# Transformer block with differential attention, pooling and a grouped 32-expert MoE

A Trainium2 kernel in Tile, and a series of changes to it. Each change is traced through the code, then its result is given.

The kernel normalises and projects the 512 tokens, runs pooling and attention branches, merges them, and adds the result to the residual held in `acc`, two tiles of tag `S`. After the second norm it routes each token and gathers tokens into 64 slots per expert with one-hot matrices `P`, one group of four experts at a time. The experts run two at a time over sixteen pairs: gate and up matmuls, `ffn_h`, a transpose in `ffn_hT`, `half_down` (`quarter_down` in the last pair), and a one-hot scatter back into `acc`; `run_overflow` handles blocks beyond the 64 slots in a device loop. Weight pieces stream through 22 slots of tag `S`, 2 KB work tiles through 8 slots of tag `T`, and all matmul results through 8 PSUM banks. Tile generates the semaphores and gives out slots and banks.

## The inputs

The reference program's inputs, by name, type and shape:

~~~text
x: float32 [1, 512, 1024]
norm1_g: float32 [1, 1024]
w_in: float32 [1, 1024, 4096]
pool_w: float32 [1, 4, 128, 128]
pool_scale: float32 [1, 512]
w_pool_up: float32 [1, 512, 1024]
q_norm_g: float32 [1, 64]
k_norm_g: float32 [1, 64]
lambda_q1: float32 [1, 64]
lambda_k1: float32 [1, 64]
lambda_q2: float32 [1, 64]
lambda_k2: float32 [1, 64]
subln_g: float32 [1, 128]
w_attn_up: float32 [1, 512, 1024]
w_out: float32 [1, 1024, 1024]
norm2_g: float32 [1, 1024]
w_router_group: float32 [1, 1024, 4]
b_router_group: float32 [1, 4]
w_router_expert: float32 [1, 1024, 32]
b_router_expert: float32 [1, 32]
w_expert_gate: float32 [1, 32, 1024, 512]
w_expert_up: float32 [1, 32, 1024, 512]
w_expert_down: float32 [1, 32, 512, 1024]
~~~

## The kernel

This version passes the check below. Parts that the changes do not touch are left out, as marked.

~~~python
import math
from contextlib import ExitStack
import concourse.bass as bass
import concourse.tile as tile
from concourse import mybir
from concourse.bass import ds
from concourse._compat import with_exitstack
F32 = mybir.dt.float32
F32R = mybir.dt.float32r
BF16 = mybir.dt.bfloat16
F16 = mybir.dt.float16
I32 = mybir.dt.int32
U32 = mybir.dt.uint32
AF = mybir.ActivationFunctionType
OP = mybir.AluOpType
AX = mybir.AxisListType
ET = mybir.EngineType
SEQ, D = 512, 1024
NT, ND = SEQ // 128, D // 128
H, HD = 4, 64
POOL_W = (2, 4, 8, 16)
OFF_POOL, OFF_Q, OFF_K, OFF_V, OFF_GP, OFF_GA = 0, 512, 1024, 1536, 2048, 3072
NG, EPG, NE = 4, 8, 32
DE = 512
CAP = 64
NOV = 16
EPS = 1e-6
LAM_INIT = 0.8 - 0.6 * math.exp(-0.3 * 0)
NEG = -1.0e30
HN_SCALE = 2.0 ** 10
W_SCALE = 2.0 ** 14
NBIG = 22
NSM = 8
WARM = 12
LEAD = 6
OUT_ORDER = ((0, 0), (1, 0), (0, 1), (2, 0), (1, 1), (3, 0), (2, 1), (3, 1))
STG = 2
PF = (6, 4, 3, 4)
P_OVER = 6
HOLD = 2
@with_exitstack
def hybrid_block_kernel(
    ctx: ExitStack,
    tc: tile.TileContext,
    x: bass.AP,
    norm1_g: bass.AP,
    w_in: bass.AP,
    pool_w: bass.AP,
    pool_scale: bass.AP,
    w_pool_up: bass.AP,
    q_norm_g: bass.AP,
    k_norm_g: bass.AP,
    lambda_q1: bass.AP,
    lambda_k1: bass.AP,
    lambda_q2: bass.AP,
    lambda_k2: bass.AP,
    subln_g: bass.AP,
    w_attn_up: bass.AP,
    w_out: bass.AP,
    norm2_g: bass.AP,
    w_rg: bass.AP,
    b_rg: bass.AP,
    w_re: bass.AP,
    b_re: bass.AP,
    w_gate: bass.AP,
# ... lines 66 to 68 left out
):
# ... lines 70 to 74 left out
    const = ctx.enter_context(tc.tile_pool(name="const", bufs=1))
    tiny = ctx.enter_context(tc.tile_pool(name="tiny", bufs=3))
    big = ctx.enter_context(tc.tile_pool(name="big", bufs=NBIG))
    sm = ctx.enter_context(tc.tile_pool(name="sm", bufs=NSM))
    psum = ctx.enter_context(tc.tile_pool(name="psum", bufs=8, space=bass.MemoryType.PSUM))
    ctx.enter_context(tc.manual_schedule())
    names = iter(range(10 ** 6))
    def S(shape, dt=F32, name="s"):
        return big.tile(shape, dt, tag="S", name=f"{name}{next(names)}")
    def T(name="t"):
        return sm.tile([128, 512], F32, tag="T", name=f"{name}{next(names)}")
    def T_half(name):
        return sm.tile([128, 1024], F16, tag="T", name=f"{name}{next(names)}")
    def bank(name="b", shape=(128, 512)):
        return psum.tile(list(shape), F32, tag="B", name=f"{name}{next(names)}")
    def small(shape, tag, dt=F32, bufs=3):
        return tiny.tile(shape, dt, tag=tag, name=f"{tag}{next(names)}", bufs=bufs)
    mm = nc.tensor.matmul
    tt = nc.vector.tensor_tensor
    ts = nc.vector.tensor_scalar
    stt = nc.vector.scalar_tensor_tensor
    def f(ap):
        return ap.bitcast(F32)
    xt = [S([128, 2, D], name="x") for _ in range(2)]
    def x_tile(t):
        return xt[t // 2][:, t % 2, :]
    def load_x(t):
        nc.sync.dma_start(x_tile(t), x_rows[t * 128:(t + 1) * 128, :])
    def bcast(ap, n):
        return bass.AP(tensor=ap.tensor, offset=ap.offset, ap=[[0, 128], [1, n]])
    pieces = []
    for c0 in (OFF_Q, OFF_K, OFF_V, OFF_POOL, OFF_GP, OFF_GP + 512, OFF_GA):
# ... lines 107 to 109 left out
    N_GEMM = len(pieces)
# ... lines 111 to 113 left out
    def stage_to(n):
        while n_loaded[0] < min(n, len(pieces)):
            i = n_loaded[0]
            w, k0, c0 = pieces[i]
            st = S([128, 4, 512], name="w")
            nc.sync.dma_start(st, w[k0 * 128:(k0 + 4) * 128, c0:c0 + 512].rearrange("(k p) c -> p k c", p=128))
            staged[i] = st
            n_loaded[0] += 1
    def split_to(n):
        while n_split[0] < min(n, 4 * len(pieces)):
# ... lines 124 to 127 left out
            src, hi, lo = staged[i][:, c, :], ready[i][0][:, c, :], ready[i][1][:, c, :]
            if pieces[i][0] is w_in:
                g = g1c[:, pieces[i][1] + c:pieces[i][1] + c + 1]
                nc.scalar.mul(hi, src, g)
                stt(lo, src, g, f(hi), op0=OP.mult, op1=OP.subtract)
            else:
                nc.scalar.copy(hi, src)
                tt(lo, src, f(hi), op=OP.subtract)
            if c == 3:
# ... lines 137 to 139 left out
    g1c = const.tile([128, ND], F32, name="g1c")
    load_x(0)
    load_x(1)
    nc.sync.dma_start(g1c, bass.AP(tensor=norm1_g.tensor, offset=norm1_g.offset, ap=[[1, 128], [128, ND]]))
    stage_to(1)
    for t in range(2, NT):
        load_x(t)
    stage_to(2)
    jp = const.tile([128, 128], F32, name="jp")
    nc.gpsimd.iota(jp, pattern=[[1, 128]], base=0, channel_multiplier=-1, allow_small_or_imprecise_dtypes=True)
    ident = const.tile([128, 128], F32, name="ident")
    ts(ident, jp, 0.0, None, op0=OP.is_equal)
    ident_h = const.tile([128, 128], F16, name="ident_h")
    mhalf = const.tile([128, 8], F32, name="mhalf")
    nc.gpsimd.memset(mhalf, -0.5)
    def rsqrt(r, ms):
        nc.gpsimd.tensor_tensor(r, ms, mhalf[:, :ms.shape[-1]], op=OP.pow)
    qk_g = const.tile([128, 2], F32, name="qk_g")
    lam_v = T("lam_v")[:, :4 * HD].rearrange("p (i d) -> p i d", i=4)
    cols = const.tile([128, 8], F32, name="cols")
    wgrp = T("wgrp")[:, :512].rearrange("p (g d) -> p g d", g=4)
    wr = const.tile([128, ND, NG + NE], F32, name="wr")
    br = const.tile([128, NG + NE], F32, name="br")
    for i, g in enumerate((q_norm_g, k_norm_g)):
        for m in range(2):
            nc.sync.dma_start(qk_g[m * 64:(m + 1) * 64, i:i + 1],
                              bass.AP(tensor=g.tensor, offset=g.offset, ap=[[1, 64], [1, 1]]))
    stage_to(4)
    for i, v in enumerate((lambda_q1, lambda_k1, lambda_q2, lambda_k2)):
        nc.sync.dma_start(lam_v[:, i, :], bcast(v, HD))
    nc.sync.dma_start(cols[:, 0:4], bass.AP(tensor=pool_scale.tensor, offset=pool_scale.offset,
# ... lines 171 to 175 left out
    g2c = const.tile([128, ND], F32, name="g2c")
    g2p = const.tile([128, ND], F32, name="g2p")
    nc.sync.dma_start(g2p, bass.AP(tensor=norm2_g.tensor, offset=norm2_g.offset, ap=[[ND, 128], [1, ND]]))
    nc.sync.dma_start(g2c, bass.AP(tensor=norm2_g.tensor, offset=norm2_g.offset, ap=[[1, 128], [128, ND]]))
    nc.sync.dma_start(br[:, :NG], bcast(b_rg, NG))
    nc.sync.dma_start(br[:, NG:], bcast(b_re, NE))
    bias4 = S([128, H, SEQ], name="bias")
    rc = const.tile([128, 16], F32, name="rc")
    neglam = const.tile([128, 1], F32, name="neglam")
# ... lines 185 to 190 left out
    def late_consts():
        for h in range(H):
            ts(bias4[:, h, :], dist, -(2.0 ** (-8.0 * (h + 1) / H)), None, op0=OP.mult)
        nc.vector.reciprocal(rc, rc)
        nc.vector.tensor_copy(ident_h, ident)
        ts(g2c, g2c, 1.0 / HN_SCALE, None, op0=OP.mult)
        ts(g2p, g2p, 1.0 / HN_SCALE, None, op0=OP.mult)
        tt(wr, wr, g2c[:, :, None].to_broadcast([128, ND, NG + NE]), op=OP.mult)
        ts(qk_g[:, 0:1], qk_g[:, 0:1], HD ** -0.5, None, op0=OP.mult)
        ts(cols[:, 4:5], cols[:, 4:5], 1.0 - LAM_INIT, None, op0=OP.mult)
        lsum = const.tile([128, 2], F32, name="lsum")
# ... lines 202 to 208 left out
    rst = const.tile([128, NT], F32, name="rst")
    def h_norm(t):
        xn = S([128, 2, D], name="xn")
        ss = small([128, 1], "ss")
        nc.scalar.activation(xn[:, 1, :], x_tile(t), AF.Square, accum_out=ss)
        ms = small([128, 1], "ms")
        ts(ms, ss, 1.0 / D, EPS, op0=OP.mult, op1=OP.add)
        rsqrt(rst[:, t:t + 1], ms)
        nc.vector.tensor_scalar(xn[:, 0, :], x_tile(t), rst[:, t:t + 1], None, op0=OP.mult)
        return xn
    def h_transpose(t, xn):
        for half in range(2):
            p = bank("tx", (128, 4, 128))
            for j in range(4):
                c = half * 4 + j
                nc.tensor.transpose(p[:, j, :], xn[:, 0, c * 128:(c + 1) * 128], ident)
            hi, lo = hT[half]
            s = slice(t * 128, (t + 1) * 128)
            nc.scalar.copy(hi[:, :, s], p)
            tt(lo[:, :, s], p, f(hi[:, :, s]), op=OP.subtract)
    def tok_unit(b, i, kh, t, src, first, last, mid=None):
        whi, wlo = ready[i]
        ahi, alo = src[kh]
        s = slice(t * 128, (t + 1) * 128)
        for k in range(4):
            mm(b, ahi[:, k, s], whi[:, k, :], start=first and k == 0, stop=False)
            mm(b, ahi[:, k, s], wlo[:, k, :], start=False, stop=False)
            mm(b, alo[:, k, s], whi[:, k, :], start=False, stop=last and k == 3)
            if k == 1 and mid:
                mid()
    def ch_unit(b, i, blk, src, first, last):
        whi, wlo = ready[i]
        ahi, alo = src
        s = slice(blk * 128, (blk + 1) * 128)
        for k in range(4):
            mm(b, whi[:, k, s], ahi[:, k, :], start=first and k == 0, stop=False)
            mm(b, whi[:, k, s], alo[:, k, :], start=False, stop=False)
            mm(b, wlo[:, k, s], ahi[:, k, :], start=False, stop=last and k == 3)
    qkT = {}
    def qk_norm(b):
        qs = T("qs")
        sq = T("sq")
        nc.scalar.activation(sq[:, :512], b, AF.Square)
        nc.scalar.copy(qs[:, :512], b)
        ms = small([128, 8], "ms8")
        nc.vector.tensor_reduce(ms, sq[:, :512].rearrange("p (a b) -> p a b", b=HD), axis=AX.X, op=OP.add)
        ts(ms, ms, 1.0 / HD, EPS, op0=OP.mult, op1=OP.add)
        r = small([128, 8], "r8")
        rsqrt(r, ms)
        q3 = qs[:, :512].rearrange("p (a b) -> p a b", b=HD)
        tt(q3, q3, r[:, :, None].to_broadcast([128, 8, HD]), op=OP.mult)
        return qs
    def qk_transpose(qs, which, t):
        p = bank("tq", (128, 4, 128))
        for h in range(H):
            nc.tensor.transpose(p[:, h, :], qs[:, h * 128:(h + 1) * 128], ident)
        if t == 0:
            qkT[which] = S([128, H, SEQ], name="qkT")
        dst = qkT[which]
        nc.scalar.mul(dst[:, :, t * 128:(t + 1) * 128], p, qk_g[:, which:which + 1])
    oT = []
    def attention():
# ... lines 271 to 294 left out
        def combine(c):
            i, h = divmod(c, H)
            n = (i + 1) * 128
            ssum = st["s", i]
            p0, p1 = st.pop(("p", c))
            r = small([128, 1], "r1")
            nc.vector.reciprocal(r, ssum[:, h, 1:2])
            cf = small([128, 1], "cf")
            stt(cf, r, neglam, ssum[:, h, 0:1], op0=OP.mult, op1=OP.mult)
            stt(p0[:, :n], p1[:, :n], cf, p0[:, :n], op0=OP.mult, op1=OP.add)
            st["a", c] = p0
        def transpose_a(c):
            i, h = divmod(c, H)
            a = st.pop(("a", c))
            b = bank("ta", (128, 4, 128))
            for j in range(i + 1):
                nc.tensor.transpose(b[:, j, :], a[:, j * 128:(j + 1) * 128], ident)
            aT = T("aT")
            nc.scalar.copy(aT[:, :(i + 1) * 128], b[:, :i + 1, :].rearrange("p a b -> p (a b)"))
            st["aT", c] = aT
        def av(c):
            i, h = divmod(c, H)
            if h == 0:
                st["o", i] = bank("o", (128, H, 128))
            aT = st.pop(("aT", c))
            for j in range(i + 1):
                mm(st["o", i][:, h, :], aT[:, j * 128:(j + 1) * 128], vv[:, j, h * 128:(h + 1) * 128],
                   start=j == 0, stop=j == i)
# ... lines 323 to 338 left out
        def o_transpose(i):
            if i == 0:
                oT.extend((S([128, H, SEQ], F32R, name="oTh"), S([128, H, SEQ], F32R, name="oTl")))
            on = st.pop(("on", i))
            b = bank("to", (128, H, 128))
            for h in range(H):
                nc.tensor.transpose(b[:, h, :], on[:, h * 128:(h + 1) * 128], ident)
            s = slice(i * 128, (i + 1) * 128)
            nc.scalar.mul(oT[0][:, :, s], b, cols[:, 4:5])
            stt(oT[1][:, :, s], b, cols[:, 4:5], f(oT[0][:, :, s]), op0=OP.mult, op1=OP.subtract)
# ... lines 349 to 364 left out
    def pool_group(g, b):
        w = POOL_W[g]
        PAD = 16
# ... lines 368 to 391 left out
    def tick():
        unit_no[0] += 1
        u = unit_no[0]
        split_to(u + LEAD + max(0, u - 4 * N_GEMM))
        due = [x for x in tasks if x[0] <= u]
        for x in due:
            tasks.remove(x)
        for x in due:
            x[1]()
    def after(n, fn):
        tasks.append((unit_no[0] + n, fn))
# ... lines 403 to 421 left out
    split_to(8)
    def qk_done(b, which, t):
        qs = qk_norm(b)
        after(4, lambda: qk_transpose(qs, which, t))
# ... lines 426 to 437 left out
    def att_step():
        for _ in att:
            after(2, att_step)
            break
# ... lines 442 to 450 left out
    def ch_group(i0, src2, evac):
        bs = [bank("g") for _ in range(4)]
        for kh in range(len(src2)):
            i = i0 + kh
            for blk in range(4):
                ch_unit(bs[blk], i, blk, src2[kh], kh == 0, kh == len(src2) - 1)
                if kh == len(src2) - 1:
                    evac(blk, bs[blk])
                tick()
    def evac_u(g, b):
        gen = pool_group(g, b)
        next(gen)
        after(2, lambda: next(gen))
        after(4, lambda: next(gen))
    ch_group(6, hT, evac_u)
    gate_raw = {}
    def evac_gate(n):
        gate_raw[n] = S([128, 4, SEQ], name="gate")
        def go(blk, b):
            nc.scalar.copy(gate_raw[n][:, blk, :], b)
        return go
# ... lines 472 to 474 left out
    def sigmoid(n):
        for blk in range(4):
            nc.scalar.activation(gate_raw[n][:, blk, :], gate_raw[n][:, blk, :], AF.Sigmoid)
    merged = {}
    def evac_pool(n):
        def go(blk, b):
            tt(gate_raw[n][:, blk, :], b, gate_raw[n][:, blk, :], op=OP.mult)
        return go
    def evac_attn(n):
        def go(blk, b):
            if blk == 0:
                merged[n] = (S([128, 4, SEQ], F32R, name="mh"), S([128, 4, SEQ], F32R, name="ml"))
            m = T("m")[:, :SEQ]
            tt(m, b, gate_raw[2 + n][:, blk, :], op=OP.mult)
            tt(m, m, gate_raw[n][:, blk, :], op=OP.add)
            hi, lo = merged[n]
            nc.scalar.copy(hi[:, blk, :], m)
            tt(lo[:, blk, :], m, f(hi[:, blk, :]), op=OP.subtract)
        return go
# ... lines 494 to 502 left out
    def evac_ga1(blk, b):
        nc.scalar.activation(gate_raw[3][:, blk, :], b, AF.Sigmoid)
# ... lines 505 to 507 left out
    def acc_t(t):
        return acc[t // 2][:, t % 2, :]
    for t in range(2):
        nc.sync.dma_start(acc[t], x_rows[t * 256:(t + 1) * 256, :].rearrange("(t p) d -> p t d", p=128))
# ... lines 512 to 514 left out
    for e in range(0, NE, 2):
        for w in "guq" if e == NE - 2 else "gud":
            for part in range(4 if w == "q" else 2):
                for par in range(2):
                    order.append((w, e + par, part))
    e_next = [0]
    def expert_ap(w, e, half):
        e = ds(e, 1) if isinstance(e, int) else e
        if w == "q":
            return w_down[e].rearrange("e (p j) n -> p (e j) n", j=4)[:, :, 256 * half:256 * (half + 1)]
        if w == "d":
            return w_down[e].rearrange("e (p j) n -> p (e j) n", j=4)[:, 2 * half:2 * half + 2, :]
        src = w_gate if w == "g" else w_up
        return src[e].rearrange("e (p j) n -> p (e j) n", j=8)[:, 4 * half:4 * half + 4, :]
    def prefetch(n):
        for _ in range(n):
            if e_next[0] < len(order):
                key = order[e_next[0]]
                e_next[0] += 1
                st = S({"d": [128, 2, 1024], "q": [128, 4, 256]}.get(key[0], [128, 4, 512]), name="e")
                nc.sync.dma_start(st, expert_ap(*key))
                ew[key] = st
    hn = []
    iota_g = const.tile([128, NG], F32, name="iota_g")
    nc.gpsimd.iota(iota_g, pattern=[[-1, NG]], base=NG, channel_multiplier=0, allow_small_or_imprecise_dtypes=True)
    iota_u = const.tile([128, NE], F32, name="iota_u")
    nc.gpsimd.iota(iota_u, pattern=[[1, NE]], base=0, channel_multiplier=0, allow_small_or_imprecise_dtypes=True)
    slot1 = const.tile([128, CAP], F32, name="slot1")
    nc.gpsimd.iota(slot1, pattern=[[1, CAP]], base=1, channel_multiplier=0, allow_small_or_imprecise_dtypes=True)
    ones_b = const.tile([128, 128], BF16, name="ones_b")
    nc.gpsimd.memset(ones_b, 1.0)
    tri = const.tile([128, 128], BF16, name="tri")
    ts(tri, jp, 0.0, None, op0=OP.is_gt)
    A_b = const.tile([128, NT, NE], BF16, name="A_b")
    R1 = const.tile([128, NT, NE], F32, name="R1")
    Wst = const.tile([128, NT, NE, 3], F16, name="Wst")
    tok_id = const.tile([128, NT], F32, name="tok_id")
    nc.gpsimd.iota(tok_id, pattern=[[128, NT]], base=1, channel_multiplier=1, allow_small_or_imprecise_dtypes=True)
    nc.gpsimd.tensor_copy(Wst[:, :, :, 2], tok_id[:, :, None].to_broadcast([128, NT, NE]))
    tok_row = const.tile([128, SEQ], F32, name="tok_row")
    nc.gpsimd.iota(tok_row, pattern=[[1, SEQ]], base=1, channel_multiplier=0, allow_small_or_imprecise_dtypes=True)
    sel = {}
    first = {}
    def x2_half(t, hf, b):
        a = acc_t(t)[:, hf * 512:(hf + 1) * 512]
        tt(a, b, a, op=OP.add)
        if hf == 0:
            sel[t] = {"ss": small([128, 2], "ss2", bufs=4)}
        nc.scalar.activation(T("sq2")[:, :512], a, AF.Square, accum_out=sel[t]["ss"][:, hf:hf + 1])
    def x2_rstd(t):
        ss = sel[t]["ss"]
        ms = small([128, 1], "ms")
        tt(ms, ss[:, 0:1], ss[:, 1:2], op=OP.add)
        ts(ms, ms, HN_SCALE ** -2 / D, HN_SCALE ** -2 * EPS, op0=OP.mult, op1=OP.add)
        sel[t]["r"] = small([128, 1], "r2", bufs=4)
        rsqrt(sel[t]["r"], ms)
    def hn_split(t):
        hn_hi(t)
        hn_lo(t, 0, ND)
    def hn_parts(t):
        return (z[:, t] for z in hn)
    def x2_cols(t):
        return acc_t(t).rearrange("p (q j) -> p j q", j=ND)
    def hn_hi(t):
        if t == 0:
            hn.extend(S([128, NT, ND, 128], F16, name="hn") for _ in range(2))
        hi, _ = hn_parts(t)
        nc.scalar.mul(hi, x2_cols(t), sel[t]["r"])
    def hn_lo(t, j0, j1):
        hi, lo = hn_parts(t)
        stt(lo[:, j0:j1], x2_cols(t)[:, j0:j1], sel[t]["r"], hi[:, j0:j1], op0=OP.mult, op1=OP.subtract)
    def rt_transpose(t, hf):
        sel[t]["T", hf] = T("xgT")[:, :512].rearrange("p (j q) -> p j q", j=4)
        p = bank("th", (128, 4, 128))
        for j in range(4):
            c = hf * 4 + j
            nc.tensor.transpose(p[:, j, :], acc_t(t)[:, c * 128:(c + 1) * 128], ident)
        nc.scalar.copy(sel[t]["T", hf], p)
    def rt_logits(t, *halves):
        if t in (0, NT - 1) and 0 in halves:
            first["lg", t] = bank("lg", (128, NT, 128))
        q = sel[t]
        q["lg"] = first["lg", NT - 1 if t == NT - 1 else 0][:, t]
        for hf in halves:
            for j in range(4 * hf, 4 * hf + 4):
                mm(q["lg"][:, :NG + NE], q["T", hf][:, j % 4, :], wr[:, j, :], start=j == 0, stop=j == ND - 1)
    def select_ops(t):
        q = sel[t]
# ... lines 603 to 605 left out
        mg = small([128, 1], "mg", bufs=4)
        nc.vector.tensor_reduce(mg, lg[:, :NG], axis=AX.X, op=OP.max)
        yield
        cand = small([128, NG], "cand")
        best = small([128, 1], "best")
        stt(cand, lg[:, :NG], mg, iota_g, op0=OP.is_equal, op1=OP.mult)
        yield
        nc.vector.tensor_reduce(best, cand, axis=AX.X, op=OP.max)
        yield
        pen = small([128, NG], "pen")
# ... lines 616 to 622 left out
        top = small([128, 8], "top", bufs=4)
        nc.vector.max(top, le)
        yield
        idx = small([128, 8], "idx", U32)
        nc.vector.max_index(idx, top, le)
        yield
        idf = small([128, 2], "idf", bufs=4)
        nc.vector.tensor_copy(idf, idx[:, 0:2])
        yield
        o1 = small([128, NE], "o1", bufs=4)
# ... lines 633 to 637 left out
    def rt_select(*tiles):
        gens = [select_ops(t) for t in tiles]
        while gens:
            for g in list(gens):
                try:
                    next(g)
                except StopIteration:
                    gens.remove(g)
    def rt_rank(t):
        rk = sel[t]["lg"][:, 64:64 + NE]
        for s in range(t):
            mm(rk, ones_b, A_b[:, s, :], start=s == 0, stop=False)
        mm(rk, tri, A_b[:, t, :], start=t == 0, stop=True)
        stt(R1[:, t, :], rk, 1.0, A_b[:, t, :], op0=OP.add, op1=OP.mult)
    def rt_weights(t):
# ... lines 653 to 662 left out
        rs = small([128, 2], "rs")
        nc.vector.reciprocal(rs, sums)
        pp = small([128, 2], "pp")
        ps = small([128, 1], "ps")
        ts(pp, pv, rs[:, 1:2], None, op0=OP.mult)
        tt(ps, pp[:, 0:1], pp[:, 1:2], op=OP.add)
        rp = small([128, 1], "rp")
        nc.vector.reciprocal(rp, ps)
        ts(pp, pp, rs[:, 0:1], rp, op0=OP.mult, op1=OP.mult)
        wt = small([128, NE], "wt")
# ... lines 673 to 675 left out
        stt(wt, o2, W_SCALE, wt, op0=OP.mult, op1=OP.add)
        nc.vector.tensor_copy(Wst[:, t, :, 0], wt)
        tt(Wst[:, t, :, 1], wt, Wst[:, t, :, 0], op=OP.subtract)
    def ranked(t):
        rt_rank(t)
        prep_P(0, t, t + 1, first)
    def gather_first(t, ks=(0, 1)):
        gather(P_of(first), 4 * CAP, t, t + 1, first, ks)
    def out_proj():
        i = N_GEMM
        bs = [bank("wo") for _ in range(NT)]
        prefetch(PF[0])
        for kq in range(2):
            for t in range(NT):
# ... lines 690 to 693 left out
                tick()
        prefetch(PF[1])
        last = NT - 1
        bs = {}
        mid = None
        for n, (t, kq) in enumerate(OUT_ORDER):
            if kq == 0:
                bs[t] = bank("wo")
            tok_unit(bs[t], i + 2 + kq, kq, t, merged, kq == 0, kq == 1, mid)
            mid = None
# ... lines 704 to 714 left out
                rt_logits(last, 0)
            tick()
        prefetch(PF[2])
        assert not tasks, tasks
        gather_first(0, (0,))
        rt_transpose(last, 1)
        gather_first(0, (1,))
        rt_logits(last, 1)
        hn_hi(last)
        ranked(last - 1)
        gather_first(1)
        gather_first(last - 1, (0,))
        rt_select(last)
        rt_rank(last)
        gather_first(last - 1, (1,))
        prep_P(0, last, last + 1, first)
        hn_lo(last, 0, 4)
        hn_lo(last, 4, 8)
        prefetch(PF[3])
        gather_first(last)
        groups[0] = first
        for t in range(NT):
            rt_weights(t)
    def make_P(P, col, sl):
        ne, n_slot = P.shape[1:]
        tt(P, sl[:, None, :].to_broadcast([128, ne, n_slot]), col[:, :, None].to_broadcast([128, ne, n_slot]),
           op=OP.is_equal)
    def gather(P, n, t0, t1, st, ks=(0, 1), part=None):
        per = 512 // n
        if t0 == 0 and 0 in ks and part in (None, 0):
            st["x"] = S([128, ND, n], name="xT")
        which = range(ND // per) if part is None else range(2 * part, 2 * part + 2)
        if t0 == 0 and 0 in ks:
            st.setdefault("b", {}).update({i: bank("xg", (128, per, n)) for i in which})
        for k in ks:
            for i in which:
                b = st["b"][i]
                for t in range(t0, t1):
                    for j in range(per):
                        mm(b[:, j, :], hn[k][:, t, i * per + j, :], P(t),
                           start=t + k + j == 0, stop=t == NT - 1 and k == 1 and j == per - 1)
                if t1 == NT and k == 1:
                    jj = slice(i * per, (i + 1) * per)
                    tt(st["x"][:, jj, :], b, g2p[:, jj, None].to_broadcast([128, per, n]), op=OP.mult)
        return st["x"]
    def slot_info(P, e):
        bw = bank("ws")
        for t in range(NT):
            mm(bw[:, :6], P(t), Wst[:, t, e:e + 2, :].rearrange("p e k -> p (e k)"), start=t == 0, stop=t == NT - 1)
        ws = small([128, 6], "ws", bufs=4)
        nc.vector.tensor_copy(ws, bw[:, :6])
        wv = small([128, 1], "wv", bufs=4)
        for par in range(2):
            r = slice(par * CAP, (par + 1) * CAP)
            ts(wv[r], ws[r, 3 * par:3 * par + 1], ws[r, 3 * par + 1:3 * par + 2], 1.0 / W_SCALE, op0=OP.add,
               op1=OP.mult)
        return ws, wv
    def scatter_mat(ws):
        PT = T("PT")[:, :SEQ].bitcast(F32R)
        ts(PT, tok_row, ws[:, 2:3], None, op0=OP.is_equal)
        return PT
    def ffn_in(b, xs, w, half):
        for k in range(4):
            j = half * 4 + k
            for par in range(len(xs)):
                s = slice(par * CAP, (par + 1) * CAP)
                mm(b[s, :], xs[par][:, j, :], w[par][:, k, :], start=j == 0, stop=j == 7)
    def ffn_h(bg_, bu, np_):
        sg = T("sg")[:, :512]
        nc.scalar.activation(sg[:np_], bg_[:np_], AF.Silu)
        h = T("h")[:, :512].rearrange("p (j q) -> p j q", j=4)
        tt(h[:np_], bu[:np_].rearrange("p (q j) -> p j q", j=4), sg[:np_].rearrange("p (q j) -> p j q", j=4),
           op=OP.mult)
        return h
    def ffn_hT(h, np_, copy):
        b = bank("ht", (128, 4, 128))
        for j in range(4):
            nc.tensor.transpose(b[:, j, :np_], h[:np_, j, :], ident[:np_, :np_])
        hTt = T("hT")[:, :512].rearrange("p (j q) -> p j q", j=4)
        copy(hTt[:, :, :np_], b[:, :, :np_])
        return hTt
    def quarter_down(hTt, wv, w, q, np_, yhl=None, by=None):
        split = len(w) == 2 and isinstance(w[0], list)
        n = len(w[0]) if split else len(w)
        y = (bank("y") if by is None else by)[:, :256]
        for j in range(4):
            for par in range(n):
                s = slice(par * CAP, (par + 1) * CAP)
                r = w[j // 2][par][:, j % 2, q * 256:(q + 1) * 256] if split else w[par][:, j, :]
                mm(y[s, :], hTt[:, j, s], r, start=j == 0, stop=j == 3)
        if yhl is None:
            yhl = T("yq")[:, :512].bitcast(F32R).rearrange("p (k c) -> p k c", k=2)
        nc.scalar.mul(yhl[:np_, 0], y[:np_], wv[:np_])
        stt(yhl[:np_, 1], y[:np_], wv[:np_], f(yhl[:np_, 0]), op0=OP.mult, op1=OP.subtract)
        return yhl
    def quarter_scatter(PT, q, yhl, np_, store, bs=None):
        cs = slice(q * 256, (q + 1) * 256)
        for tp in range(NT // 2):
            b = (bank("sc") if bs is None else bs).rearrange("p (i c) -> p i c", i=2)
            for i in range(2):
                t = 2 * tp + i
                for k in range(2):
                    mm(b[:, i, :], PT[:np_, t * 128:(t + 1) * 128], yhl[:np_, k, :], start=k == 0, stop=k == 1)
            a = acc[tp][:, :, cs]
            tt(a, b, a, op=OP.add)
            if store:
                nc.sync.dma_start(out_rows[tp * 256:(tp + 1) * 256, cs].rearrange("(t p) c -> p t c", p=128), a)
    def half_down(hTt, wv, w, hf):
        y = bank("y")
        for j in range(4):
            for par in range(2):
                r = slice(par * CAP, (par + 1) * CAP)
                mm(y[r, :], hTt[:, j, r], w[j // 2][par][:, j % 2, hf * 512:(hf + 1) * 512], start=j == 0, stop=j == 3)
        hi, lo = (T(n)[:, :512].bitcast(F32R) for n in ("yh", "yl"))
        nc.scalar.mul(hi, y, wv)
        stt(lo, y, wv, f(hi), op0=OP.mult, op1=OP.subtract)
        return hi, lo
    def scatter_mms(PT, hf, y2, t):
        b = bank("sc")
        for k in range(2):
            mm(b, PT[:, t * 128:(t + 1) * 128], y2[k], start=k == 0, stop=k == 1)
        def add():
            a = acc_t(t)[:, hf * 512:(hf + 1) * 512]
            tt(a, b, a, op=OP.add)
        return add
    def take(w, e, part):
        return [ew.pop((w, e + par, part)) for par in range(2)]
    groups = {}
    def prep_P(g, t0, t1, st):
        if t0 == 0:
            st["P"] = T_half("P")[:, :NT * 4 * CAP].rearrange("p (t e s) -> p t e s", t=NT, e=4)
        for t in range(t0, t1):
            make_P(st["P"][:, t], R1[:, t, 4 * g:4 * g + 4], slot1)
    def P_of(st):
        return lambda t: st["P"][:, t].rearrange("p e s -> p (e s)")
    out_proj()
    prev = None
    ov_i = const.tile([128, NOV + 1], I32, name="ov_i")
    offs = const.tile([128, NOV], F32, name="offs")
    def list_overflow():
        cnt = bank("cnt")
        for t in range(NT):
            mm(cnt[:, :NE], ones_b, A_b[:, t, :], start=t == 0, stop=t == NT - 1)
        nb = const.tile([128, NE], F32, name="nb")
        ts(nb, cnt[:, :NE], float(CAP), None, op0=OP.is_gt)
        for b in range(2, SEQ // CAP):
            stt(nb, cnt[:, :NE], float(b * CAP), nb, op0=OP.is_gt, op1=OP.add)
        end = const.tile([128, 2, NE], F32, name="end")
        nc.vector.tensor_copy(end[:, 0, :], nb)
        k, cur = 1, 0
        while k < NE:
            nc.vector.tensor_copy(end[:, 1 - cur, :k], end[:, cur, :k])
            tt(end[:, 1 - cur, k:], end[:, cur, k:], end[:, cur, :NE - k], op=OP.add)
            cur, k = 1 - cur, 2 * k
        iota_o = const.tile([128, NOV], F32, name="iota_o")
# ... lines 870 to 873 left out
        ov = const.tile([128, NOV + 1], F32, name="ov")
        nc.vector.tensor_reduce(ov[:, :NOV], before, axis=AX.X, op=OP.add)
        ts(ov[:, :NOV], ov[:, :NOV], float(NE - 1), None, op0=OP.min)
        nc.vector.tensor_copy(ov[:, NOV:], end[:, cur, NE - 1:])
        nc.vector.tensor_copy(ov_i, ov)
        tt(before, before, nb[:, None, :].to_broadcast([128, NOV, NE]), op=OP.mult)
        nc.vector.tensor_reduce(offs, before, axis=AX.X, op=OP.add)
        tt(offs, iota_o, offs, op=OP.subtract)
        ts(offs, offs, 1.0, float(CAP), op0=OP.add, op1=OP.mult)
    def run_overflow():
        n_over = nc.values_load(ov_i[0:1, NOV:NOV + 1], min_val=0, max_val=NOV - 1)
        w = S([128, 4, 512], name="ow")
        scr = S([128, 4, 512], name="oscr")
        xT = scr[:, 0].rearrange("p (j s) -> p j s", j=ND)
        sg, hTt = scr[:, 1], scr[:, 3].rearrange("p (j q) -> p j q", j=4)
        h = scr[:, 2].rearrange("p (j q) -> p j q", j=4)
        P = T_half("oP")[:, :NT * CAP].rearrange("p (t s) -> p t s", t=NT)
        PT = T("oPT")[:, :SEQ].bitcast(F32R)
        yq = T("oy")[:, :512].bitcast(F32R).rearrange("p (k c) -> p k c", k=2)
        banks = [bank("ob") for _ in range(7)]
        rcol = small([128, NT], "rcol", bufs=1)
        wcol = small([128, NT, 2], "wcol", F16, bufs=1)
        wv = small([128, 4], "owv", bufs=1)
        with tc.For_i(0, n_over, 1) as i:
            e = nc.values_load(ov_i[0:1, ds(i, 1)], min_val=0, max_val=NE - 1)
            ts(rcol, R1[:, :, ds(e, 1)].rearrange("p t o -> p (t o)"), offs[:, ds(i, 1)], None, op0=OP.subtract)
            nc.vector.tensor_copy(wcol, Wst[:, :, ds(e, 1), 0:2].rearrange("p t o k -> p t (o k)"))
            bx, bt, bw = banks[0].rearrange("p (j s) -> p j s", j=ND), banks[1], banks[2]
            for t in range(NT):
                make_P(P[:, t:t + 1], rcol[:, t:t + 1], slot1)
                for j in range(ND):
                    for k in range(2):
                        mm(bx[:, j, :], hn[k][:, t, j, :], P[:, t, :], start=t == 0 and j + k == 0,
                           stop=t == NT - 1 and j + k == ND)
                mm(bw[:CAP, :2], P[:, t, :], wcol[:, t, :], start=t == 0, stop=t == NT - 1)
                mm(bt[:CAP, t * 128:(t + 1) * 128], P[:, t, :], ident_h, start=True, stop=True)
            tt(xT, bx, g2p[:, :, None].to_broadcast([128, ND, CAP]), op=OP.mult)
            nc.vector.tensor_copy(PT[:CAP], bt[:CAP])
            nc.vector.tensor_copy(wv[:CAP, 0:2], bw[:CAP, :2])
            ts(wv[:CAP, 2:3], wv[:CAP, 0:1], wv[:CAP, 1:2], 1.0 / W_SCALE, op0=OP.add, op1=OP.mult)
            for k, b in (("g", banks[3]), ("u", banks[4])):
                for half in range(2):
                    nc.sync.dma_start(w, expert_ap(k, ds(e, 1), half))
                    ffn_in(b, [xT], [w], half)
            nc.scalar.activation(sg[:CAP], banks[3][:CAP], AF.Silu)
            tt(h[:CAP], banks[4][:CAP].rearrange("p (q j) -> p j q", j=4),
               sg[:CAP].rearrange("p (q j) -> p j q", j=4), op=OP.mult)
            bh = banks[1].rearrange("p (j q) -> p j q", j=4)
            for j in range(4):
                nc.tensor.transpose(bh[:, j, :CAP], h[:CAP, j, :], ident[:CAP, :CAP])
            nc.vector.tensor_copy(hTt[:, :, :CAP], bh[:, :, :CAP])
            for q in range(4):
                wq = w.rearrange("p a b -> p (a b)")[:, :1024].rearrange("p (j c) -> p j c", j=4)
                nc.sync.dma_start(wq, expert_ap("q", ds(e, 1), q))
                quarter_down(hTt, wv[:, 2:3], [wq], q, CAP, yq, banks[5])
                quarter_scatter(PT, q, yq, CAP, False, banks[6])
    info = {}
    def infos(g):
        for par in range(2):
            c = par * 2 * CAP
            st = groups[g]
            info[2 * g + par] = slot_info(lambda t: P_of(st)(t)[:, c:c + 2 * CAP], 4 * g + 2 * par)
    for p in range(NE // 2):
        e = 2 * p
        g = p // 2
        st = groups[g]
        c0 = (p % 2) * 2 * CAP
        last_pair = p == NE // 2 - 1
        xs = [st["x"][:, :, c0 + par * CAP:c0 + (par + 1) * CAP] for par in range(2)]
        more = g + 1 < NE // 4
        if p % 2 == 1 and more:
            groups[g + 1] = {}
            prep_P(g + 1, 0, NT, groups[g + 1])
        bg_ = bank("gate")
        for half in range(2):
            ffn_in(bg_, xs, take("g", e, half), half)
        prefetch(4)
        bu = bank("up")
        for half in range(2):
            ffn_in(bu, xs, take("u", e, half), half)
        prefetch(4 - HOLD * (p == P_OVER))
        h = ffn_h(bg_, bu, 128)
        adds = [scatter_mms(*prev, t) for t in range(3)] if prev else []
        if p == 0:
            infos(0)
        hTt = ffn_hT(h, 128, nc.scalar.copy)
        if prev:
            adds.append(scatter_mms(*prev, 3))
        for add in adds:
            add()
        PT = scatter_mat(info[p][0])
        wv = info[p][1]
        if p % 2 == 1 and more:
            gather(P_of(groups[g + 1]), 4 * CAP, 0, NT, groups[g + 1])
            infos(g + 1)
        if last_pair:
            yq = {}
            for q in range(4):
                yq[q] = quarter_down(hTt, wv, take("q", e, q), q, 128)
                if q > 0:
                    quarter_scatter(PT, q - 1, yq[q - 1], 128, True)
            quarter_scatter(PT, 3, yq[3], 128, True)
            break
        halves = [take("d", e, half) for half in range(2)]
        y0 = half_down(hTt, wv, halves, 0)
        y1 = half_down(hTt, wv, halves, 1)
        for t in range(NT):
            scatter_mms(PT, 0, y0, t)()
        prev = (PT, 1, y1)
        if p == P_OVER:
            run_overflow()
        prefetch(4 + HOLD * (p == P_OVER))
        if p == 1:
            list_overflow()
_INS = ['x', 'norm1_g', 'w_in', 'pool_w', 'pool_scale', 'w_pool_up', 'q_norm_g', 'k_norm_g', 'lambda_q1', 'lambda_k1',
        'lambda_q2', 'lambda_k2', 'subln_g', 'w_attn_up', 'w_out', 'norm2_g', 'w_router_group', 'b_router_group',
        'w_router_expert', 'b_router_expert', 'w_expert_gate', 'w_expert_up', 'w_expert_down']
_OUTS = [((1, 512, 1024), 'float32')]
def kernel(**inputs):
    import numpy as _np
    import concourse.bacc as _bacc
    from concourse.bass_utils import run_bass_kernel_spmd as _run
    nc = _bacc.Bacc("TRN2", target_bir_lowering=False, num_devices=1)
    arrays, args = {}, []
    for name in _INS:
        a = _np.ascontiguousarray(inputs[name])
        arrays[f"in_{name}_dram"] = a
        args.append(nc.dram_tensor(f"in_{name}_dram", a.shape, mybir.dt.from_np(a.dtype), kind="ExternalInput").ap())
    for i, (shape, dtype) in enumerate(_OUTS):
        args.append(nc.dram_tensor(f"out_{i}_dram", shape, mybir.dt.float32, kind="ExternalOutput").ap())
    with tile.TileContext(nc) as tc:
        hybrid_block_kernel(tc, *args)
    r = _run(nc, [arrays], core_ids=[0])
    return r.results[0]["out_0_dram"]
~~~

## The check

Each version is built for the chip and then run in the instruction-level simulator with its race detector on. The run must end, and the outputs must be finite and agree with the reference within bounds. A version can fail by a data race (a PSUM bank conflict among them), a semaphore race, a deadlock, NaN or inf, wrong values, a read of memory that it has not written, or a refusal by the build. The simulator fills memory that was never written with NaN and refuses most reads of bytes that still belong to an earlier tile. Tile gives a tile its slot at its first write; tiles of one tag take their slots in the order in which the code first writes them, while other ready work may be reordered; a deadlock over slots is found when the kernel is built.

## Change 1, to the kernel above

~~~diff
--- before.py
+++ after.py
@@ -786,12 +786,12 @@
         tt(h[:np_], bu[:np_].rearrange("p (q j) -> p j q", j=4), sg[:np_].rearrange("p (q j) -> p j q", j=4),
            op=OP.mult)
         return h
-    def ffn_hT(h, np_, copy):
+    def ffn_hT(h, np_):
         b = bank("ht", (128, 4, 128))
         for j in range(4):
             nc.tensor.transpose(b[:, j, :np_], h[:np_, j, :], ident[:np_, :np_])
         hTt = T("hT")[:, :512].rearrange("p (j q) -> p j q", j=4)
-        copy(hTt[:, :, :np_], b[:, :, :np_])
+        nc.vector.tensor_copy(hTt[:, :, :np_], b[:, :, :np_])
         return hTt
     def quarter_down(hTt, wv, w, q, np_, yhl=None, by=None):
         split = len(w) == 2 and isinstance(w[0], list)
@@ -829,14 +829,13 @@
         nc.scalar.mul(hi, y, wv)
         stt(lo, y, wv, f(hi), op0=OP.mult, op1=OP.subtract)
         return hi, lo
-    def scatter_mms(PT, hf, y2, t):
-        b = bank("sc")
-        for k in range(2):
-            mm(b, PT[:, t * 128:(t + 1) * 128], y2[k], start=k == 0, stop=k == 1)
-        def add():
+    def half_scatter(PT, hf, y2, t0=0, t1=NT):
+        for t in range(t0, t1):
+            b = bank("sc")
+            for k in range(2):
+                mm(b, PT[:, t * 128:(t + 1) * 128], y2[k], start=k == 0, stop=k == 1)
             a = acc_t(t)[:, hf * 512:(hf + 1) * 512]
             tt(a, b, a, op=OP.add)
-        return add
     def take(w, e, part):
         return [ew.pop((w, e + par, part)) for par in range(2)]
     groups = {}
@@ -953,14 +952,13 @@
             ffn_in(bu, xs, take("u", e, half), half)
         prefetch(4 - HOLD * (p == P_OVER))
         h = ffn_h(bg_, bu, 128)
-        adds = [scatter_mms(*prev, t) for t in range(3)] if prev else []
+        if prev:
+            half_scatter(*prev, 0, 3)
         if p == 0:
             infos(0)
-        hTt = ffn_hT(h, 128, nc.scalar.copy)
+        hTt = ffn_hT(h, 128)
         if prev:
-            adds.append(scatter_mms(*prev, 3))
-        for add in adds:
-            add()
+            half_scatter(*prev, 3, 4)
         PT = scatter_mat(info[p][0])
         wv = info[p][1]
         if p % 2 == 1 and more:
@@ -977,8 +975,7 @@
         halves = [take("d", e, half) for half in range(2)]
         y0 = half_down(hTt, wv, halves, 0)
         y1 = half_down(hTt, wv, halves, 1)
-        for t in range(NT):
-            scatter_mms(PT, 0, y0, t)()
+        half_scatter(PT, 0, y0)
         prev = (PT, 1, y1)
         if p == P_OVER:
             run_overflow()
~~~

The change moves the copy in `ffn_hT` to VectorE and replaces `scatter_mms` with its delayed `add` by `half_scatter`, which adds each bank right after its matmuls. Two things are to be checked: whether every `sc` and `ht` bank is released by work that needs no later bank, and whether each matmul on `hTt`, `prev` and `acc` still uses complete data in the new VectorE order.

A pair with `prev` takes banks in the order `gate`, `up`, three `sc`, `ht`, one `sc`: seven of eight even if none came back. VectorE runs the product in `ffn_h`, three adds, the `hTt` copy, then the fourth add. Each add needs its own bank's two matmuls; TensorE meets those of the first three before the transposes and those of the fourth after them. The copy needs the transposes, which need `h`, already written ahead of the adds. No reader waits for a later bank. In tag `T`, `prev` (three tiles), an odd pair's `P`, `sg`, `h`, `hT` and `PT` make exactly eight.

`half_down` reads `hTt` after the copy in code order, so Tile makes its matmuls wait for VectorE. The ranges 0 to 3 and 3 to 4 cover all four token tiles of `prev`, and the call on `y0` uses the default 0 to `NT`. Within a bank `start` is at `k` = 0 and `stop` at `k` = 1, so `tt` reads the sum of both halves. Every scatter add into `acc` is a VectorE `tt` on a tracked tile, so none is lost.

Verdict: it passes the check.

Result: the version passed the check.

## Change 2, on top of change 1

~~~diff
--- before.py
+++ after.py
@@ -35,7 +35,7 @@
 LEAD = 6
 OUT_ORDER = ((0, 0), (1, 0), (0, 1), (2, 0), (1, 1), (3, 0), (2, 1), (3, 1))
 STG = 2
-PF = (6, 4, 3, 4)
+PF = (6, 4, 3, 5)
 P_OVER = 6
 HOLD = 2
 @with_exitstack
~~~

The change raises the last entry of `PF` from 4 to 5, so one more expert piece is loaded before `gather_first(last)` and stays ahead from there on. Two things are to be checked: whether the `NBIG` slots of tag `S` hold the added piece and still leave one for the first write of `xT`, and whether `HOLD` still leaves `run_overflow` slots for `ow` and `oscr`.

Before `gather_first(last)` the calls of `prefetch` now load 6 + 4 + 3 + 5 = 18 pieces, each an `S` tile. None is popped by `take` until the pair loop. Two `acc` tiles stay live through the last scatter, and two `hn` tiles stay live for later gathers and `run_overflow`. That is 18 + 4 = 22, all of `NBIG`. `xT` was named in the first `gather` call, but its first write is `tt(st["x"][:, jj, :], b, ...)` under `t1 == NT and k == 1`, in code after `prefetch(PF[3])`. The eighteenth piece is therefore written first and takes the slot that `xT` had in the version it starts from.

Now the circle closes. `xT` waits for a slot. The first pieces to be released are the four `g` pieces of pair 0, read by `ffn_in(bg_, xs, ...)`. Those matmuls take `xs` from `st["x"]`, which is `xT`, still unwritten. `acc` and `hn` also end only after pairs have run. No slot returns, and the build stops in a deadlock. `run_overflow` at `p` = 6 is never reached, so `HOLD` does not matter.

Verdict: it deadlocks.

Result: the version deadlocked.

~~~text
DeadlockException: Deadlock detected!
Tile xT507_2759 (needed by I-2878, InstTensorTensor from kernel.py::758) is waiting for a slot of tag 'S' of pool 'big' (bufs=22); all of that tag's slots are held by acc399_2197, acc400_2198, e417_2307, e418_2309, e419_2311, e420_2313, e421_2315, e422_2317, e441_2476, e442_2478, e443_2480, e444_2482, e504_2753, e505_2755, e506_2757, e524_2858, e525_2860, e526_2862, e527_2864, e528_2866, hn452_2537, hn453_2538.
If the tiles on a line above must be live at the same time, raise bufs= for their tag or give some of them another tag.
  line 1001, in kernel: with tile.TileContext(nc) as tc:
~~~

## Change 3, on top of change 1

~~~diff
--- before.py
+++ after.py
@@ -829,8 +829,8 @@
         nc.scalar.mul(hi, y, wv)
         stt(lo, y, wv, f(hi), op0=OP.mult, op1=OP.subtract)
         return hi, lo
-    def half_scatter(PT, hf, y2, t0=0, t1=NT):
-        for t in range(t0, t1):
+    def half_scatter(PT, hf, y2):
+        for t in range(NT):
             b = bank("sc")
             for k in range(2):
                 mm(b, PT[:, t * 128:(t + 1) * 128], y2[k], start=k == 0, stop=k == 1)
@@ -940,7 +940,7 @@
         last_pair = p == NE // 2 - 1
         xs = [st["x"][:, :, c0 + par * CAP:c0 + (par + 1) * CAP] for par in range(2)]
         more = g + 1 < NE // 4
-        if p % 2 == 1 and more:
+        if p % 2 == 0 and more:
             groups[g + 1] = {}
             prep_P(g + 1, 0, NT, groups[g + 1])
         bg_ = bank("gate")
@@ -953,17 +953,16 @@
         prefetch(4 - HOLD * (p == P_OVER))
         h = ffn_h(bg_, bu, 128)
         if prev:
-            half_scatter(*prev, 0, 3)
+            half_scatter(*prev)
         if p == 0:
             infos(0)
-        hTt = ffn_hT(h, 128)
-        if prev:
-            half_scatter(*prev, 3, 4)
         PT = scatter_mat(info[p][0])
         wv = info[p][1]
-        if p % 2 == 1 and more:
-            gather(P_of(groups[g + 1]), 4 * CAP, 0, NT, groups[g + 1])
-            infos(g + 1)
+        hTt = ffn_hT(h, 128)
+        if more:
+            gather(P_of(groups[g + 1]), 4 * CAP, 0, NT, groups[g + 1], part=p % 2)
+            if p % 2 == 1:
+                infos(g + 1)
         if last_pair:
             yq = {}
             for q in range(4):
~~~

The change builds the next group's `P` at even `p`, splits its `gather` over two pairs through `part`, and scatters all of `prev` before `ffn_hT`. Two things are to be checked: whether tag `S` has a slot for the next `xT` while the current `st["x"]` and the prefetched pieces are still held, and whether the two `part` calls together fill every chunk of one `st["x"]` before it is read.

At an even `p` the slots of tag `S` at `gather` are two `acc`, two `hn`, the current `xT` and 17 pieces: 22 of 22. The next `xT` waits on VectorE. The four `d` pieces come back through the matmuls of `half_down`, which need `hTt`, copied on VectorE ahead of `gather`, and two `y` banks beside the two `xg`. TensorE reaches them without the waiting `tt`. `xT` takes one of four slots and `prefetch(4)` three. Its fourth piece waits for the odd pair's `g` pieces, already loaded and needing only the current `xT`. At `p` = 6 only 15 pieces stand, so `xT` finds a slot at once, and after the `d` pieces go 17 slots are held, which leaves room for `ow` and `oscr`.

`part` 0 covers `i` 0 and 1, chunks 0 to 3; `part` 1 covers chunks 4 to 7. Only `part` 0 makes `st["x"]`, and each call runs all `t` and both `k`, so its banks finish inside it. `groups[g + 1]` and its `P` are made once, at even `p`. `xs` first reads the tile in the pair after both calls. In tag `T`, `prev`, `P`, `sg`, `h`, `PT` and `hT` make eight. At `run_overflow`, `P`, `PT`, the two halves of `y1`, `oP`, `oPT` and `oy` make seven.

Verdict: it passes the check.

Result: the version passed the check.

## Change 4, to the kernel above

~~~diff
--- before.py
+++ after.py
@@ -791,7 +791,7 @@
         for j in range(4):
             nc.tensor.transpose(b[:, j, :np_], h[:np_, j, :], ident[:np_, :np_])
         hTt = T("hT")[:, :512].rearrange("p (j q) -> p j q", j=4)
-        copy(hTt[:, :, :np_], b[:, :, :np_])
+        nc.vector.tensor_copy(hTt[:, :, :np_], b[:, :, :np_])
         return hTt
     def quarter_down(hTt, wv, w, q, np_, yhl=None, by=None):
         split = len(w) == 2 and isinstance(w[0], list)
@@ -941,7 +941,7 @@
         last_pair = p == NE // 2 - 1
         xs = [st["x"][:, :, c0 + par * CAP:c0 + (par + 1) * CAP] for par in range(2)]
         more = g + 1 < NE // 4
-        if p % 2 == 1 and more:
+        if p % 2 == 0 and more:
             groups[g + 1] = {}
             prep_P(g + 1, 0, NT, groups[g + 1])
         bg_ = bank("gate")
~~~

The change makes `ffn_hT` copy `hTt` on VectorE whatever `copy` is, and calls `prep_P` for the next group at even `p` instead of odd. Two things are to be checked: whether the `NSM` slots of tag `T` suffice with the next `P` held through an extra pair, `run_overflow` included, and whether the `hTt` copy ahead of the delayed `adds` leaves enough free banks.

An even pair writes `T` tiles in the order `P`, `sg`, `h`, `hT`, `PT`. Beside the three tiles of `prev` this makes eight, which is `NSM`. Before the `y` halves come, `sg` has been read by the product, `h` by the transposes and `prev` by its scatters. `P`, `hT`, `PT` and four halves are then seven. The odd pair starts with the same `P` and adds no second one, so its count is equal. Pair 0 has the first group's `P` extra but no `prev`. At `run_overflow`, `P`, `PT` and the two halves of `y1` stay live; `oP`, `oPT` and `oy` bring them to seven. `R1` is final after `out_proj`, so the early `P` has the same values.

The banks in order are `gate`, `up`, three `sc`, `ht` and the fourth `sc`: seven of eight. The `hTt` copy stands on VectorE before the four adds and needs only the transposes, whose input `h` VectorE wrote before. The adds follow and free all four `sc` banks without needing any `xg`.

Verdict: it passes the check.

Result: the version passed the check.

## Change 5, on top of change 4

~~~diff
--- before.py
+++ after.py
@@ -791,7 +791,7 @@
         for j in range(4):
             nc.tensor.transpose(b[:, j, :np_], h[:np_, j, :], ident[:np_, :np_])
         hTt = T("hT")[:, :512].rearrange("p (j q) -> p j q", j=4)
-        nc.vector.tensor_copy(hTt[:, :, :np_], b[:, :, :np_])
+        copy(hTt[:, :, :np_], b[:, :, :np_])
         return hTt
     def quarter_down(hTt, wv, w, q, np_, yhl=None, by=None):
         split = len(w) == 2 and isinstance(w[0], list)
~~~

The change lets `ffn_hT` use its `copy` argument again, so `nc.scalar.copy` fills `hTt` on ScalarE, while `prep_P` stays at even `p`. Two things are to be checked: whether the `ht` bank is read and released in ScalarE order without waiting on work behind it, and whether tag `T` has slots for `hTt` and `scatter_mat` while the next group's `P` is held.

On ScalarE a pair runs `Silu` in `ffn_h`, then the `hTt` copy, then the `mul` calls of `half_down`. The copy waits for the four transposes into `ht`. These need `h`, which VectorE forms from `sg` and `bu`, and stand on TensorE after the first three `sc` banks. With `gate`, `up` and the fourth `sc` that is seven of eight banks, so none of these seven waits for another's release. The delayed `adds` on VectorE are not needed by the copy, and the copy is not needed by them: each reads only its own `sc` bank and `acc`. `half_down` waits for the copy through Tile's dependency on `hTt`.

In tag `T` an even pair after pair 0 enters with three tiles of `prev` and writes `P`, `sg`, `h`, `hT` and, in `scatter_mat`, `PT`: eight of eight with nothing yet released. In an odd pair `P` is the one made before, so the sum is the same. The next tiles are the `y` halves. By then the transposes have read `h`, the product `sg` and the scatters `prev`, leaving `P`, `hT`, `PT` and four halves, seven.

Verdict: it passes the check.

Result: the version passed the check.

## Change 6, on top of change 4

~~~diff
--- before.py
+++ after.py
@@ -941,7 +941,7 @@
         last_pair = p == NE // 2 - 1
         xs = [st["x"][:, :, c0 + par * CAP:c0 + (par + 1) * CAP] for par in range(2)]
         more = g + 1 < NE // 4
-        if p % 2 == 0 and more:
+        if p % 2 == 1 and more:
             groups[g + 1] = {}
             prep_P(g + 1, 0, NT, groups[g + 1])
         bg_ = bank("gate")
~~~

The change moves the creation of `groups[g + 1]` and its `prep_P` back from even to odd `p`, leaving the `hTt` copy on VectorE. Two things are to be checked: whether `P` of the next group is complete before `gather` and `infos(g + 1)` read it in the same pair, and whether tag `T` has a slot for that `P` beside `prev` and the tiles of `ffn_h`.

At odd `p` the branch stores a new dict and `prep_P` writes it with four `make_P` calls, `t` = 0 to 3, on VectorE before `bg_` is begun. Its inputs `R1` and `slot1` were finished before the pair loop. `gather` runs under the same test later in the pair and multiplies by `P(t)` for all four `t`. `infos(g + 1)` reads columns 0 to 127 and 128 to 255 of each 256-wide row of `P`. Both read the tile that `prep_P` wrote, so Tile makes TensorE wait for it.

From the even pair, tag `T` can still hold `PT`, `hT` and the four `y` halves: six. `P` is the seventh and `sg` the eighth. `sg` needs the gate matmuls, which stand behind the reads of `hT` and the `y0` halves. The Trainium skill's TensorE page says matmuls complete in program order, so those three slots are free when `h` is written. Then `prev`, `P`, `sg`, `h`, `hT` and `PT` are eight. The VectorE copy of `hTt` precedes the adds and needs only `ht`; with the fourth `sc`, seven banks of eight are taken before the adds.

Verdict: it passes the check.

Result: the version passed the check.
